# A change to a kernel

A Trainium2 kernel in raw Bass. Each change is traced through the code before it is run; then its result is given, and at the end why.

## The inputs

From the reference program:

~~~python
D_MODEL = 1024
BATCH = 1
SEQ = 256
DEPTH = 1
DEC_BATCH = 1
DEC_SEQ = 512
PAST_LEN = 128
GRID_W = 64
N_MEM = 256
ATT_HEADS = 8
ATT_KV_HEADS = 2
HEAD_DIM = 64
ATT_WIDTH = ATT_HEADS * HEAD_DIM
KV_WIDTH = ATT_KV_HEADS * HEAD_DIM
Q_BLOCK = 128
ROPE_THETA = 10000.0
ROPE_AXIS_DIM = HEAD_DIM // 2
CONV_WIDTH = D_MODEL - ATT_WIDTH
CONV_KSIZE = 31
MIX_WIDTH = ATT_WIDTH + CONV_WIDTH
IN_WIDTH = ATT_WIDTH + 2 * KV_WIDTH + 2 * CONV_WIDTH
MEM_HEADS = 4
MEM_HEAD_DIM = D_MODEL // MEM_HEADS
N_GROUPS = 4
EXPERTS_PER_GROUP = 8
N_EXPERTS = N_GROUPS * EXPERTS_PER_GROUP
TOP_K = 2
D_EXPERT = 256
LN_EPS = 1e-5
RMS_EPS = 1e-6
DEEPNORM_ALPHA = (2.0 * DEPTH) ** 0.25
DEEPNORM_BETA = (8.0 * DEPTH) ** -0.25
kernel_name = 'hybrid_bidir_encoder_gqa_conformer_hmoe'
~~~

The reference program's inputs, by name, type and shape:

~~~text
x_prompt: float32 [1, 256, 1024]
x_sample: float32 [1, 512, 1024]
mem_prompt: float32 [1, 256, 1024]
mem_sample: float32 [1, 256, 1024]
ln_in_g: float32 [1024]
ln_in_b: float32 [1024]
ln_mem_g: float32 [1024]
ln_mem_b: float32 [1024]
w_in: float32 [1, 1024, 1792]
q_norm_g: float32 [1, 64]
k_norm_g: float32 [1, 64]
conv_w: float32 [1, 31, 512]
conv_b: float32 [1, 512]
conv_ln_g: float32 [1, 512]
conv_ln_b: float32 [1, 512]
w_mix_out: float32 [1, 1024, 1024]
ln1_g: float32 [1, 1024]
ln1_b: float32 [1, 1024]
w_cq: float32 [1, 1024, 1024]
w_ck: float32 [1, 1024, 1024]
w_cv: float32 [1, 1024, 1024]
w_co: float32 [1, 1024, 1024]
ln2_g: float32 [1, 1024]
ln2_b: float32 [1, 1024]
w_router_g: float32 [1, 1024, 4]
b_router_g: float32 [1, 4]
w_router_e: float32 [1, 4, 1024, 8]
b_router_e: float32 [1, 4, 8]
w_e_gate: float32 [1, 32, 1024, 256]
w_e_up: float32 [1, 32, 1024, 256]
w_e_down: float32 [1, 32, 256, 1024]
ln3_g: float32 [1, 1024]
ln3_b: float32 [1, 1024]
~~~

## The kernel

This version passes the check below. Parts that the changes do not touch are left out, as marked.

~~~python
from contextlib import ExitStack
import concourse.bass as bass
from concourse import mybir
F32 = mybir.dt.float32
BF16 = mybir.dt.bfloat16
I32 = mybir.dt.int32
U32 = mybir.dt.uint32
ALU = mybir.AluOpType
ACT = mybir.ActivationFunctionType
AX = mybir.AxisListType
P = 128
D = 1024
KC = D // P
SEQS = ((0, 256), (256, 512))
T = sum(n for _, n in SEQS)
NT = T // P
# ... lines 17 to 45 left out
def weight_slabs(w_in, w_mix, w_ck, w_cv, w_cq, w_co):
    return [("a", w_in[:, 768:1280]), ("g", w_in[:, 1280:1792]), ("q", w_in[:, 0:512]), ("kv", w_in[:, 512:768]),
# ... lines 48 to 51 left out
            ("co0", w_co[:, 0:512]), ("co1", w_co[:, 512:1024])]
# ... lines 53 to 65 left out
            for i in range(length // P):
                out.append((n, s, h, i, N_MEM))
            n += 1
    return out
SELF, CROSS = self_units(), cross_units()
QKV_ORDER = [("q", 0), ("q", 1), ("kv", 0), ("kv", 1)] + [(what, i) for i in range(2, NT) for what in ("q", "kv")]
S_AHEAD = 3
STEPS = len(SELF) // 2
GQ = 2 * P
QKT_AT = {3: (2, 3), 6: (4, 5)}
CK_AT = {k: n for n, k in enumerate((0, 1, 2, 3, 4, 5, 6, 7, 8, 10, 11, 13, 14, 15, 16, 17))}
MIX_AT = {19 + n: n for n in range(8)}
# ... lines 78 to 84 stand in the diff
def expert_blocks():
    blocks = [("pair", n, n + 1) for n in range(0, FIXED, 2)]
    ranks, pos = [], FIXED
    nxt = {"B": 0, "M": RANK_CAP.index(128), "P": RANK_CAP.index(64)}
    for what in MIX:
        if what == "P":
            blocks.append(("pair", pos, pos + 1))
        else:
            blocks += [("one", pos, half) for half in range(2 if what == "B" else 1)]
        for _ in range(2 if what == "P" else 1):
            ranks.append(nxt[what])
            nxt[what] += 1
# ... lines 97 to 111 left out
def plan_banks():
    place, used, turn = {}, [0] * 8, {}
    def take(kind, key):
        banks = {"mm": (0, 1, 2, 3), "tr": (4, 5), "pv": (6, 7), "first": (4, 5, 6, 7)}[kind]
        b = banks[turn.get(kind, 0) % len(banks)]
        turn[kind] = turn.get(kind, 0) + 1
        place[key] = (b, used[b])
        used[b] += 1
    for i in range(NT):
        for j in range(2):
            take("first", ("hT", 0, i, j))
    for i in range(MT):
        for j in range(2):
            take("tr", ("mT", i, j))
    for c in range(CC):
        for s in range(2):
            take("mm", ("a", c, s))
            take("mm", ("g", c, s))
    for what, i in QKV_ORDER:
        take("mm", (what, i))
    turn["mm"] += turn["mm"] % 2
    for key in ("qT", "kT"):
        turn["tr"] += turn["tr"] % 2
    def qk(i):
        take("tr", ("qT", i))
        take("tr", ("kT", i))
    qk(0)
    qk(1)
    for k in range(STEPS + 3):
        if k < STEPS:
            take("mm", ("sS", 2 * k))
            take("mm", ("sS", 2 * k + 1))
        if 2 <= k < STEPS + 2:
            take("tr", ("sT", 2 * k - 4))
            take("tr", ("sT", 2 * k - 3))
        if k >= 4 and k % 2 == 0:
            take("pv", ("sO", (k - 4) // 2))
        for i in QKT_AT.get(k, ()):
            qk(i)
        if CK_AT.get(k, 1) % 2 == 0:
            take("pv", ("ck", CK_AT[k] // 2))
        if MIX_AT.get(k, 1) % 2 == 0:
            take("pv", ("mix", *divmod(MIX_AT[k] // 2, 2)))
        for what, at in (("mean", MEAN_AT), ("var", VAR_AT)):
            if k == at:
                take("mm", (what, 0))
                take("mm", (what, 1))
    for a, term in MIX_TERMS:
        take("mm", ("mx", a, term))
    for i in range(MT):
        for j in range(2):
            take("tr", ("hT", 1, i, j))
    for term in TERMS:
        for i in range(MT // 2):
            take("mm", ("cv", term, i))
    for i in range(MT, NT):
        for j in range(2):
            take("tr", ("hT", 1, i, j))
    for term in TERMS:
        for c in range(CQ_CHUNKS):
            take("mm", ("cq", term, c))
    for u in range(len(CROSS)):
        take("mm", ("xS", u))
        take("tr", ("xT", u))
    for n in range(CROSS[-1][0] + 1):
        for j in range(2):
            take("pv", ("xO", n, j))
# ... lines 179 to 187 stand in the diff
    take("pv", "route")
    for key in ("rank", "count", "counts", "order", "caps"):
        take("mm", key)
    take("tr", "firstD")
    for key in ("firstA", "firstB"):
        take("pv", key)
    for key in ("base", "list"):
        place[key] = (7, used[7])
        used[7] += 1
    return place, used
def encoder(nc, x, mem, w_slabs, lnp, ln_cols, rope_cos, rope_sin, q_gain, k_gain, cpar_dram, w_router, b_router,
            w_gate, w_up, w_down, y):
# ... lines 200 to 204 left out
    with ExitStack() as ctx:
# ... lines 206 to 217 left out
        memx = sb("memx", [P, 2 * D])
        hTv = hT[:, :].rearrange("p (k t) -> p k t", k=KC)
# ... lines 220 to 240 left out
        rtmp = [memx[:, 640 * n:640 * (n + 1)].rearrange("p (h d) -> p h d", h=NQK) for n in range(2)]
# ... lines 242 to 246 left out
        cstd = memx[:, 0:T]
# ... lines 248 to 250 left out
        mxS = {f"S{n + 1}": memx[:, 512 * n:512 * (n + 1)].rearrange("p (k t) -> p k t", k=4) for n in range(4)}
        def mx_rows(a):
            return [[catv[:, 4 * k:4 * k + 4, i * P:(i + 1) * P] for k in range(2)] for i in (2 * a + 3, 2 * a + 2)]
        cv_at = [(slab_names.index(f"cv{j}") % 3) for j in range(2)]
        cvB = [[ring[:, cv_at[j], 2048 * k:2048 * (k + 1)] for j in range(2)] for k in range(2)]
        cvT = {"T1": cvB[0][1], "T2": cat[:, 2048:4096], "T3": cat[:, 0:2048], "T4": cvB[1][0]}
        cvA = [[mT[k][:, :, N_MEM * h:N_MEM * (h + 1)] for k in range(2)] for h in range(2)]
        cvS = {name: a.rearrange("p (k t) -> p k t", k=4) for name, a in
               (("S1", cat[:, 4096:5120]), ("S2", cat[:, 5120:6144]), ("S3", memx[:, 0:1024]), ("S4", memx[:, 1024:2048]))}
        def cv_out(h, j, i):
            return vm[:, MT // 2 * h + i, 512 * j:512 * (j + 1)]
        co_at = [(slab_names.index(f"co{j}") % 3) for j in range(2)]
        coB = [[ring[:, co_at[j], 2048 * k:2048 * (k + 1)] for j in range(2)] for k in range(2)]
# ... lines 264 to 271 stand in the diff
        cqA = [[ring[:, cq_at[j], 2048 * k:2048 * (k + 1)] for k in range(2)] for j in range(2)]
        cqS = {"S1": ring[:, 3 - sum(cq_at), 0:2048], "S2": ring[:, 3 - sum(cq_at), 2048:4096],
               "S3": cqA[1][0], "S4": cqA[0][1]}
        cqB = [[hTv[:, 4 * k:4 * k + 4, TH * h:TH * (h + 1)] for h in range(2)] for k in range(2)]
        cqT = {"T1": cqB[0][1]}
        for name, a in (("T2", early[:, 4 * TH:8 * TH]), ("T3", early[:, 0:4 * TH]),
                        ("T4", scr[:, 2 * T:2 * T + 4 * TH])):
            cqT[name] = a.rearrange("p (k t) -> p k t", k=4)
        def cq_out(j, half, c):
            return catv[:, CQ_CHUNKS * j + c, TH * half:TH * (half + 1)]
        PTP = [hT[:, 2048 * n:2048 * (n + 1)].rearrange("p (h k t) -> p h k t", h=2, k=4) for n in range(2)]
        sprob = [hT[:, 4096 + 512 * n:4096 + 512 * (n + 1)] for n in range(4)]
        PT = [early[:, 2048 * n:2048 * (n + 1)].rearrange("p (k t) -> p k t", k=4) for n in range(2)]
        prob = [memx[:, 512 * n:512 * (n + 1)] for n in range(4)]
        mrow = [memx[:, D * n:D * (n + 1)] for n in range(2)]
# ... lines 287 to 293 left out
        act_g = [memx[:, 256 * n:256 * (n + 1)] for n in range(2)]
        hid = [memx[:, 512 + 256 * n:512 + 256 * (n + 1)] for n in range(2)]
        hidT = [memx[:, 1024 + 256 * n:1024 + 256 * (n + 1)].rearrange("p (k t) -> p k t", k=2) for n in range(2)]
# ... lines 297 to 302 left out
        before = sb("before", [P, P])
# ... lines 304 to 396 left out
        combined, cv_combined, co_combined = sem("combined"), sem("cv_combined"), sem("co_combined")
# ... lines 398 to 419 left out
        block = ctx.enter_context(nc.Block())
        def full(eng, key):
            b, n = place[key]
            eng.wait_ge(bank_full[b], n + 1)
            return ps[:, b, :]
        def was_read(eng, key):
            b, n = place[key]
            eng.wait_ge(bank_free[b], n + 1)
        def later(n):
            return not isinstance(n, int) or n >= 1
        def free(key):
            return bank_free[place[key][0]]
# ... lines 432 to 438 stand in the diff
            eng.wait_ge(slab_in[n % 3], 16 * sum(3 if slab_names[m] in ("mix0", "mix1") else 1
                                                 for m in range(n % 3, n + 1, 3)))
            return n % 3
        LN_X = list(range(NT))
        LN_M = [LN_X[-1] + 1 + i for i in range(MT)]
# ... lines 444 to 450 stand in the diff
        def gains(n):
            return hats(n) - len(FOLD)
        def dones(n):
            return n + 1 - len(FOLD)
        @block.sync
        def _(sp):
            def bcast(v):
                return v.rearrange("(a d) -> a d", a=1).to_broadcast([P, v.shape[0]])
            def load_gb(n):
                sp.dma_start(gb[:, 0, :], bcast(lnp[2 * n])).then_inc(gb_in, 16)
                sp.dma_start(gb[:, 1, :], bcast(lnp[2 * n + 1])).then_inc(gb_in, 16)
            def chunks(w, in_dram=False):
# ... lines 463 to 520 left out
            def load_d(b, e):
                sp.dma_start(wd[b], w_down[bass.ds(e, 1)].rearrange("e (p k) f -> p (e k f)", p=P)).then_inc(wd_in[b], 16)
            def expert(n):
                if n < FIXED:
                    return n
                c = 1 + 2 * LIST + RANK_AT[n - FIXED]
                return sp.value_load(ctl[0:1, c:c + 1], min_val=0, max_val=NE - 1)
            load_gu(0, 0)
            load_gu(2, 2)
            for i in range(NT):
                if i == 2:
                    full(sp, ("co7", CO_PAIRS - 1, TERMS[-1]))
                    load_d(0, 0)
# ... lines 534 to 540 stand in the diff
            full(sp, "route")
            load_d(3, 3)
            load_gu(4, 4)
            sp.wait_ge(scratch_done, 1)
            load_gu(5, 5)
            sp.wait_ge(order_ready, 1)
            for what, n in load_order():
                if what == "gu":
                    sp.wait_ge(gu_full, LAST_BLOCK[n - GU_SLOTS] + 1)
                    load_gu(n % GU_SLOTS, expert(n))
                else:
                    sp.wait_ge(down_full, LAST_BLOCK[n - D_SLOTS] + 1)
                    load_d(n % D_SLOTS, expert(n))
# ... lines 554 to 571 left out
            for i in range(NT):
                sp.wait_ge(ln_done, dones(LN_3[i]))
                sp.dma_start(y[i * P:(i + 1) * P, :], hres[:, i, :]).then_inc(y_out, 16)
            sp.wait_ge(y_out, 16 * NT)
        def ln_rows(n):
# ... lines 577 to 582 left out
            for ns in (LN_2, LN_3):
                if n in ns:
                    return hres[:, ns.index(n), :], gb[:, 0, :], gb[:, 1, :]
        def gb_wait(eng, n):
            if n in LN_1:
                eng.wait_ge(gb1_in, 32)
            else:
                eng.wait_ge(gb_in, 32 * (1 + [n in ns for ns in (LN_2, LN_3)].index(True)))
        def pool_coef(pool, n, link):
            pool.wait_ge(ln_stats, n + 1)
            if n - 2 in SHORT:
                pool.wait_ge(ln_done, dones(n - 2))
            elif n >= 2:
# ... lines 596 to 600 left out
        def pool_gain(pool, n):
            if n in SHORT or n in FOLD:
# ... lines 603 to 607 left out
        def act_hat(act, n):
            if n in SHORT:
                return
            rows, _, _ = ln_rows(n)
            act.wait_ge(ln_coef, n + 1)
            nc.scalar.activation(rows, rows, ACT.Identity, bias=lnc[:, n % 2, 1:2],
                                 scale=lnc[:, n % 2, 0:1]).then_inc(ln_hat, 1)
        def dve_stats(dve, n, link):
            rows, _, _ = ln_rows(n)
            if n >= 2:
                dve.wait_ge(ln_coef, n - 1)
            for j in range(2):
                last = nc.vector.bn_stats(stats[:, n % 2, j, :], rows[:, 512 * j:512 * (j + 1)])
            link(last)
            nc.vector.bn_aggr(mv[:, n % 2, :], stats[:, n % 2, :, :]).then_inc(ln_stats, 1)
            if n in SHORT:
                dve.wait_ge(ln_stats, n + 1)
        def dve_bias(dve, n, link):
            rows, g, b = ln_rows(n)
            gb_wait(dve, n)
            if n in SHORT:
                link(nc.vector.scalar_tensor_tensor(out=rows, in0=rows, scalar=mv[:, n % 2, 0:1], in1=g,
                                                    op0=ALU.subtract, op1=ALU.mult))
                dve.wait_ge(ln_coef, n + 1)
                nc.vector.scalar_tensor_tensor(out=rows, in0=rows, scalar=lnc[:, n % 2, 0:1], in1=b,
                                               op0=ALU.mult, op1=ALU.add).then_inc(ln_done, 1)
                return
            dve.wait_ge(ln_gain, gains(n))
            nc.vector.tensor_tensor(rows, rows, b, ALU.add).then_inc(ln_done, 1)
        @block.gpsimd
        def _(pool):
# ... lines 639 to 732 left out
            norms(LN_2, lag=0)
# ... lines 734 to 761 left out
            def scatter(j):
                if j >= 2:
                    pool.wait_ge(rows_out[j % 2], 16 * (j // 2))
                row_index(j, 1, sidx[j % 2], sidx_ready)
                pool.wait_ge(yo_a, j + 1)
                pool.wait_ge(yo_d, j + 1)
                rows_from(j % 2)
            def col(c):
                return tab[:, bass.ds(2 * c, 1)], tab[:, bass.ds(2 * c + 1, 1)]
            pool.wait_ge(route_dve, 5)
            for k in range(2):
                g.tensor_scalar(held[k][:, :, 0, :], pick[k].rearrange("p t g e -> p t (g e)"), ecol, None,
# ... lines 774 to 780 stand in the diff
            pool.wait_ge(order_ready, 1)
            for m in range(NSB):
                if m + 2 < NSB:
                    gather(m + 2)
                if m >= 1:
                    scatter(m - 1)
                if m == 2:
                    pool.wait_ge(table_init, 16)
                    for k in range(2):
                        pool.wait_ge(slots_ready, k + 1)
                        for i in range(NT):
                            g.indirect_dma_start(table_dram, bass.IndirectOffsetOnAxis(ap=slots[:, k, i:i + 1], axis=0),
# ... lines 793 to 821 left out
            norms(LN_3)
        @block.scalar
        def _(act):
# ... lines 825 to 829 left out
            def rows_T(layer, i):
                for j in range(2):
                    key = ("hT", layer, i, j)
                    bank = full(act, key)
                    dst = (catv if layer == 2 else hTv)[:, 4 * j:4 * j + 4, i * P:(i + 1) * P]
                    a.activation(dst, bank.rearrange("p (k t) -> p k t", k=4), ACT.Copy).then_inc(free(key), 1)
            def first_T(i):
# ... lines 837 to 839 left out
                for k in range(4):
                    last = a.activation(hTv[:, k, i * P:(i + 1) * P], bank[:, k * P:(k + 1) * P], ACT.Identity,
# ... lines 842 to 862 left out
            act_hat(act, LN_X[0])
            act_hat(act, LN_X[1])
            first_T(0)
            first_T(1)
            for n in LN_X[2:]:
                act_hat(act, n)
# ... lines 869 to 872 left out
            act_hat(act, LN_M[0])
            act_hat(act, LN_M[1])
# ... lines 875 to 880 left out
            act_hat(act, LN_M[2])
            act_hat(act, LN_M[3])
# ... lines 883 to 907 left out
            def exps(kind, units, u0):
                done = []
                def head_out(n):
                    s, h = next((s, h) for m, s, h, _, _ in units if m == n)
                    t0, length = SEQS[s]
                    for j in range(2):
                        key = ("xO", n, j)
                        bank = full(act, key)
                        a.activation(hTv[:, 2 * h + j, t0:t0 + length], bank[:, 0:length],
                                     ACT.Copy).then_inc(free(key), 1)
                for u, (n, s, h, i, width) in enumerate(units):
                    last = u - S_AHEAD - 2
                    if last >= 0 and units[last][0] != units[last + 1][0]:
                        head_out(units[last][0])
                        done.append(units[last][0])
# ... lines 923 to 929 left out
                for n in range(units[-1][0] + 1):
                    if n not in done:
# ... lines 932 to 994 left out
            act_hat(act, LN_1[0])
            act_hat(act, LN_1[1])
            mix_first(1)
            for i in (0, 2):
                rows_T(1, i)
                rows_T(1, i + 1)
                act_hat(act, LN_1[i + 2])
                act_hat(act, LN_1[i + 3])
            for i in range(MT // 2):
                bank = full(act, ("cv", "P1", i))
                a.activation(cv_out(0, 1, i), bank, ACT.Copy).then_inc(free(("cv", "P1", i)), 1)
            for i in range(MT, NT):
                rows_T(1, i)
            for c in range(CQ_CHUNKS):
                key = ("cq", "P1", c)
# ... lines 1010 to 1027 stand in the diff
                was_read(act, ("hT", 2, i, 1))
                a.activation(hres[:, i, :], hres[:, i, :], ACT.Copy, scale=ALPHA).then_inc(scaled, 1)
            act.wait_ge(route_dve, 1)
            a.activation(gex, gex, ACT.Exp).then_inc(route_exp, 1)
            act.wait_ge(route_dve, 2)
            a.activation(ev, ev, ACT.Exp).then_inc(route_exp, 1)
            def block_act_T(j, b):
                act.wait_ge(rowsT_full, j + 1)
                a.activation(xT[b][:, 0:4, :], ps[:, 4, :].rearrange("p (k t) -> p k t", k=4),
                             ACT.Copy).then_inc(rowsT_a, 1)
            def block_act(j, b):
                act.wait_ge(gu_full, j + 1)
                if not isinstance(j, int) or j >= 2:
# ... lines 1041 to 1063 left out
            for n in LN_3:
                act_hat(act, n)
        @block.vector
        def _(dve):
# ... lines 1068 to 1073 left out
            def x_stats(n):
                dve.wait_ge(x_in[n], 16)
                dve_stats(dve, n, link)
            def first_T(i):
# ... lines 1078 to 1080 left out
                for k in range(4):
                    last = v.tensor_scalar(hTv[:, 4 + k, i * P:(i + 1) * P], bank[:, k * P:(k + 1) * P],
# ... lines 1083 to 1093 left out
            def mem_rows(ns):
                for n in ns:
                    i = LN_M.index(n)
                    dve.wait_ge(mem_in[i % 2], 16 * (i // 2 + 1))
                    dve_stats(dve, n, link)
# ... lines 1099 to 1167 left out
            def co_weights(n):
                h = slice(1024 * (n % 2), 1024 * (n % 2) + 1024)
                slab_wait(dve, "co0")
                slab_wait(dve, "co1")
                if n < 2:
                    v.tensor_tensor(coT["T3"][:, h], coB[1][1][:, h], coB[0][1][:, h], ALU.subtract).then_inc(co_combined, 1)
                else:
                    dve.wait_ge(co_combined, 2)
                    v.tensor_tensor(coT["T2"][:, h], coT["T3"][:, h], coB[0][0][:, h], ALU.add).then_inc(co_combined, 1)
# ... lines 1177 to 1226 left out
            def residual(key, i, j):
                bank = full(dve, key)
                rows = hres[:, i, 512 * j:512 * (j + 1)]
                return v.scalar_tensor_tensor(out=rows, in0=rows, scalar=ALPHA, in1=bank, op0=ALU.mult, op1=ALU.add)
            for k in range(STEPS + 3):
# ... lines 1232 to 1241 left out
                if MIX_AT.get(k - 1, 0) % 2 == 1:
                    dve.wait_ge(resid_done, NT)
                    i, j = divmod(MIX_AT[k - 1] // 2, 2)
                    residual(("mix", i, j), i, j).then_inc(free(("mix", i, j)), 1)
# ... lines 1246 to 1264 left out
            residual(("mix", 1, 1), 1, 1).then_inc(free(("mix", 1, 1)), 1)
            def half_row(i, j):
                return hres[:, i, 512 * j:512 * (j + 1)]
            def with_residual(i, j, term_sum):
                return v.scalar_tensor_tensor(out=half_row(i, j), in0=half_row(i, j), scalar=ALPHA, in1=term_sum,
                                              op0=ALU.mult, op1=ALU.add)
            def mix_rows(a, n):
# ... lines 1272 to 1274 left out
                elif n == 2:
                    dve.wait_ge(mx_combined, 1 + 8 * a)
                    ins = v.tensor_tensor(mxS["S2"], mxS["S1"], A11, ALU.subtract)
                elif n == 3:
# ... lines 1279 to 1283 left out
            def mix_term(a, term):
# ... lines 1285 to 1289 left out
                if term == "P2":
# ... lines 1291 to 1293 left out
                elif term == "P6":
# ... lines 1295 to 1297 left out
                elif term == "P7":
# ... lines 1299 to 1302 left out
                elif term == "P4":
                    add(e, 0).then_inc(f, 1)
                elif term == "P5":
# ... lines 1306 to 1316 left out
            dve_stats(dve, LN_1[0], link)
            dve_stats(dve, LN_1[1], link)
# ... lines 1319 to 1327 left out
            mix_term(0, "P2")
            mix_term(1, "P2")
            dve.wait_ge(mx_combined, 4)
            v.tensor_tensor(mxT["T4"], mxB[1][0], mxT["T2"], ALU.subtract).then_inc(mx_combined, 1)
            mix_term(0, "P6")
            v.tensor_tensor(mxT["T1"], mxB[0][1], mxB[0][0], ALU.subtract).then_inc(mx_combined, 1)
            dve_bias(dve, LN_1[0], link)
            mix_term(0, "P7")
            dve_bias(dve, LN_1[1], link)
            mix_term(0, "P4")
            mix_term(0, "P5")
            for n in (1, 2, 3):
                mix_rows(1, n)
            dve_stats(dve, LN_1[2], link)
            mix_term(0, "P3")
            mix_rows(1, 4)
            dve_stats(dve, LN_1[3], link)
            mix_term(1, "P6")
            mix_term(1, "P7")
            dve_bias(dve, LN_1[2], link)
            mix_term(1, "P4")
            dve_bias(dve, LN_1[3], link)
            mix_term(1, "P5")
            dve_stats(dve, LN_1[4], link)
            mix_term(1, "P3")
            dve_stats(dve, LN_1[5], link)
# ... lines 1354 to 1361 left out
            dve_bias(dve, LN_1[-2], link)
            dve_bias(dve, LN_1[-1], link)
# ... lines 1364 to 1369 left out
            for i in range(MT // 2):
                was_read(dve, ("cv", "P1", i))
                cv_sum("P2", cv_out(0, 0, i), cv_out(0, 1, i), i).then_inc(free(("cv", "P2", i)), 1)
            v.tensor_tensor(cvT["T4"], cvB[1][0], cvT["T2"], ALU.subtract).then_inc(cv_combined, 1)
            for i in range(MT // 2):
                cv_sum("P6", cv_out(0, 1, i), cv_out(0, 1, i), i).then_inc(free(("cv", "P6", i)), 1)
            for i in range(MT // 2):
                was_read(dve, ("cv", "P6", i))
                cv_sum("P7", cv_out(1, 1, i), cv_out(0, 1, i), i).then_inc(free(("cv", "P7", i)), 1)
            for i in range(MT // 2):
                was_read(dve, ("cv", "P7", i))
                cv_sum("P4", cv_out(1, 0, i), cv_out(1, 1, i), i).then_inc(free(("cv", "P4", i)), 1)
            for i in range(MT // 2):
                was_read(dve, ("cv", "P4", i))
                cv_sum("P5", cv_out(1, 1, i), cv_out(1, 1, i), i)
                cv_sum("P5", cv_out(0, 1, i), cv_out(0, 1, i), i).then_inc(free(("cv", "P5", i)), 1)
            for i in range(MT // 2):
                was_read(dve, ("cv", "P5", i))
                cv_sum("P3", cv_out(0, 1, i), cv_out(0, 1, i), i).then_inc(free(("cv", "P3", i)), 1)
# ... lines 1389 to 1402 left out
            def cq_sum(term, out, other, c):
                return v.scalar_tensor_tensor(out=out, in0=full(dve, ("cq", term, c))[:, 0:TH], scalar=MHD ** -0.5,
                                              in1=other, op0=ALU.mult, op1=ALU.add)
            for c in range(CQ_CHUNKS):
                was_read(dve, ("cq", "P1", c))
                cq_sum("P2", cq_out(0, 0, c), cq_out(0, 1, c), c).then_inc(free(("cq", "P2", c)), 1)
            v.tensor_tensor(cqS["S4"], cqA[0][1], cqS["S2"], ALU.subtract).then_inc(combined, 1)
            for c in range(CQ_CHUNKS):
                cq_sum("P6", cq_out(0, 1, c), cq_out(0, 1, c), c).then_inc(free(("cq", "P6", c)), 1)
            for c in range(CQ_CHUNKS):
                was_read(dve, ("cq", "P6", c))
                cq_sum("P7", cq_out(1, 1, c), cq_out(0, 1, c), c).then_inc(free(("cq", "P7", c)), 1)
            for c in range(CQ_CHUNKS):
                was_read(dve, ("cq", "P7", c))
                cq_sum("P4", cq_out(1, 0, c), cq_out(1, 1, c), c).then_inc(free(("cq", "P4", c)), 1)
            for c in range(CQ_CHUNKS):
                was_read(dve, ("cq", "P4", c))
                cq_sum("P5", cq_out(1, 1, c), cq_out(1, 1, c), c)
                cq_sum("P5", cq_out(0, 1, c), cq_out(0, 1, c), c).then_inc(free(("cq", "P5", c)), 1)
            for c in range(CQ_CHUNKS):
                was_read(dve, ("cq", "P5", c))
                cq_sum("P3", cq_out(0, 1, c), cq_out(0, 1, c), c).then_inc(free(("cq", "P3", c)), 1)
            softmax("x", CROSS, STEPS)
            def row_sums(a, part):
# ... lines 1427 to 1437 stand in the diff
            def term_sum(a, term):
                e, l = 2 * a, 2 * a + 1
                f = free(("co7", a, term))
                if term == "P2":
                    was_read(dve, ("co7", a, "P1"))
                    link(with_residual(l, 0, coU[a]))
                    add_term(a, term, l, 0).then_inc(f, 1)
                elif term == "P6":
                    v.tensor_tensor(coU[a], full(dve, ("co7", a, term)), coU[a], ALU.add).then_inc(f, 1)
                    was_read(dve, ("co7", a, term))
                    link(with_residual(l, 1, coU[a]))
                elif term == "P7":
                    v.tensor_tensor(coV[a], full(dve, ("co7", a, term)), coU[a], ALU.add).then_inc(f, 1)
                    was_read(dve, ("co7", a, term))
                    with_residual(e, 0, coV[a])
                    link(with_residual(e, 1, coV[a]))
                elif term == "P4":
                    add_term(a, term, e, 0).then_inc(f, 1)
                elif term == "P5":
                    add_term(a, term, e, 1)
                    add_term(a, term, l, 1).then_inc(f, 1)
                    was_read(dve, ("co7", a, term))
                else:
                    add_term(a, term, l, 1).then_inc(f, 1)
                    was_read(dve, ("co7", a, term))
            for j in range(2):
                was_read(dve, ("xO", CROSS[-1][0], j))
            row_sums(0, 0)
            row_sums(0, 1)
            v.tensor_tensor(coT["T4"], coB[1][0], coT["T2"], ALU.subtract).then_inc(co_combined, 1)
            v.tensor_tensor(coT["T1"], coB[0][1], coB[0][0], ALU.subtract).then_inc(co_combined, 1)
            for term in TERMS[1:6]:
                term_sum(0, term)
            dve_stats(dve, LN_2[0], link)
            term_sum(0, "P3")
            row_sums(1, 0)
            dve_stats(dve, LN_2[1], link)
            row_sums(1, 1)
            term_sum(1, "P2")
            dve_bias(dve, LN_2[0], link)
            term_sum(1, "P6")
            term_sum(1, "P7")
            dve_bias(dve, LN_2[1], link)
            term_sum(1, "P4")
# ... lines 1482 to 1497 stand in the diff
            v.tensor_tensor(lg, bank[:, 0:NT * NR].rearrange("p (t n) -> p t n", t=NT),
                            br.rearrange("p (a n) -> p a n", a=1).to_broadcast([P, NT, NR]),
                            ALU.add).then_inc(free("route"), 1)
            was_read(dve, "route")
            dve.wait_ge(route_const, 21)
            def over(a, n):
                return a.rearrange("p (t a) -> p t a", a=1).to_broadcast([P, NT, n])
            def along(a, n):
                return a.rearrange("p (a e) -> p a e", a=1).to_broadcast([P, NT, n])
            def first_max(vals, n, top, mask, tmp, out):
                link(v.tensor_reduce(top, vals, AX.X, ALU.max))
                link(v.tensor_tensor(mask, vals, over(top, n), ALU.is_equal))
# ... lines 1510 to 1646 left out
            for m in range(NSB):
# ... lines 1648 to 1656 left out
                elif m == 1:
                    late_weights()
                elif m == 2:
# ... lines 1660 to 1679 left out
            for k, n in enumerate(LN_3):
# ... lines 1681 to 1684 left out
                dve_stats(dve, n, link)
                if k >= 2:
                    dve_bias(dve, LN_3[k - 2], link)
            for n in LN_3[-2:]:
                dve_bias(dve, n, link)
        @block.tensor
        def _(pe):
# ... lines 1692 to 1697 left out
            def done(key, last):
                last.then_inc(bank_full[place[key][0]], 1)
            def slab(name):
                w = w_slabs[slab_names.index(name)][1].shape[1]
                return ring[:, slab_wait(pe, name), 0:KC * w].rearrange("p (k c) -> p k c", k=KC)
            def product(key, out_of, lhs, rhs):
                bank = claim(key)
                for k in range(KC):
                    last = t.matmul(out_of(bank), lhs(k), rhs(k), start=(k == 0), stop=(k == KC - 1))
                return last
            def rows_T(layer, i, rows, n):
                if n in FOLD:
                    pe.wait_ge(ln_hat, hats(n))
                else:
                    pe.wait_ge(ln_done, dones(n))
                for j in range(2):
                    key = ("mT", i, j) if layer == "m" else ("hT", layer, i, j)
                    bank = claim(key)
                    for c in range(4):
                        last = t.transpose(bank[:, c * P:(c + 1) * P], rows[:, (4 * j + c) * P:(4 * j + c + 1) * P],
                                           ident[:, :])
                    done(key, last)
            def gates(c, s):
                t0, length = SEQS[s]
                for name, w in (("a", wa), ("g", wg)):
                    last = product((name, c, s), lambda k: k[:, 0:length], lambda k: w[:, k, c * P:(c + 1) * P],
                                   lambda k: hTv[:, k, t0:t0 + length])
                    done((name, c, s), last)
            pe.wait_ge(const_ready, 1)
            for i in range(2):
                rows_T(0, i, hres[:, i, :], LN_X[i])
# ... lines 1729 to 1733 left out
            for i in range(2, NT):
                rows_T(0, i, hres[:, i, :], LN_X[i])
# ... lines 1736 to 1738 left out
            wa, wg = slab("a"), slab("g")
            gates(1, 0)
            gates(1, 1)
            for i in range(2):
                rows_T("m", i, mrow[i], LN_M[i])
# ... lines 1744 to 1747 left out
            for i in range(2, MT):
                rows_T("m", i, mrow[i % 2], LN_M[i])
            def qk_T(i):
# ... lines 1751 to 1754 left out
                done(("qT", i), last)
                bank = claim(("kT", i))
                last = t.transpose(bank[:, 0:P], raw[i][:, PAIRS * P:(PAIRS + 1) * P], ident[:, :])
                done(("kT", i), last)
            wq, wkv = slab("q"), slab("kv")
            for what, i in QKV_ORDER:
                w, n = {"q": (wq, 512), "kv": (wkv, 256)}[what]
                last = product((what, i), lambda k: k[:, 0:n], lambda k: hTv[:, k, i * P:(i + 1) * P],
                               lambda k: w[:, k, :])
                done((what, i), last)
            def attention(kind, units, u0):
                def scores(u):
                    n, s, h, i, width = units[u]
                    bank = claim((kind + "S", u))
                    if u == SEQS[0][1] // P * MHEADS:
                        for c in range(CQ_CHUNKS):
                            was_read(pe, ("cq", "P3", c))
# ... lines 1772 to 1775 left out
                    done((kind + "S", u), last)
                def turn(u):
# ... lines 1778 to 1782 left out
                    done((kind + "T", u), last)
                def values(n):
                    if n == 0:
                        for i in range(MT // 2):
                            was_read(pe, ("cv", "P3", i))
# ... lines 1788 to 1792 left out
                    for j in range(2):
# ... lines 1794 to 1801 left out
                        done(key, last)
# ... lines 1803 to 1816 left out
            def self_scores(k):
                for u in (2 * k, 2 * k + 1):
# ... lines 1819 to 1823 left out
                    done(("sS", u), last)
            def self_turn(k):
                for u in (2 * k, 2 * k + 1):
# ... lines 1827 to 1831 left out
                    done(("sT", u), last)
            def self_values(g):
# ... lines 1834 to 1843 left out
                done(("sO", g), last)
            def memory_keys(n):
                c, half = divmod(n, 2)
                bank = claim(("ck", c)) if half == 0 else ps[:, place[("ck", c)][0], :]
                w = slab(f"ck{c // 4}")
# ... lines 1849 to 1851 left out
                if half == 1:
                    done(("ck", c), last)
            def early_mix(n):
# ... lines 1855 to 1860 left out
                w = slab(f"mix{j}")
# ... lines 1862 to 1864 left out
                if half == 1:
                    done(key, last)
            def channel_mean(what):
                for s, (t0, length) in enumerate(SEQS):
# ... lines 1869 to 1878 left out
                    done((what, s), last)
# ... lines 1880 to 1905 left out
            wm = [slab("mix0"), slab("mix1")]
# ... lines 1907 to 1909 left out
            def mx_term(a, term, rows, w):
# ... lines 1911 to 1913 left out
                done(("mx", a, term), last)
            def h1_T(i):
                rows_T(1, i, hres[:, i, :], LN_1[i])
            for a in range(2):
                (A11, A12), _ = mx_rows(a)
                mx_term(a, "P1", A11, mxB[0][0])
                mx_term(a, "P2", A12, mxB[1][0])
            for a in range(2):
                (A11, A12), (A21, A22) = mx_rows(a)
                pe.wait_ge(mx_combined, (4, 10)[a])
                mx_term(a, "P6", mxS["S2"], mxT["T2"])
                pe.wait_ge(mx_combined, (5, 11)[a])
                mx_term(a, "P7", mxS["S3"], mxT["T3"])
                if a == 0:
                    pe.wait_ge(mx_combined, 7)
                mx_term(a, "P4", A22, mxT["T4"])
                if a == 0:
                    pe.wait_ge(mx_combined, 8)
                mx_term(a, "P5", mxS["S1"], mxT["T1"])
# ... lines 1933 to 1935 left out
                mx_term(a, "P3", mxS["S4"], mxB[1][1])
# ... lines 1937 to 1940 left out
            def cv_term(term, rows, w):
                wk = w.rearrange("p (k c) -> p k c", k=4)
                for i in range(MT // 2):
# ... lines 1944 to 1946 left out
                    done(("cv", term, i), last)
            slab_wait(pe, "cv0")
            cv_term("P1", cvA[0][0], cvB[0][0])
            cv_term("P2", cvA[0][1], cvB[1][0])
            pe.wait_ge(cv_combined, 4)
            cv_term("P6", cvS["S2"], cvT["T2"])
            pe.wait_ge(cv_combined, 5)
            cv_term("P7", cvS["S3"], cvT["T3"])
            pe.wait_ge(cv_combined, 8)
            cv_term("P4", cvA[1][1], cvT["T4"])
            cv_term("P5", cvS["S1"], cvT["T1"])
            slab_wait(pe, "cv1")
            cv_term("P3", cvS["S4"], cvB[1][1])
            for i in range(MT, NT):
                rows_T(1, i, hres[:, i, :], LN_1[i])
# ... lines 1962 to 1964 left out
            def cq_term(term, w, rows):
                wk = w.rearrange("p (k c) -> p k c", k=4)
                for c in range(CQ_CHUNKS):
                    bank = claim(("cq", term, c))
# ... lines 1969 to 1971 left out
                    done(("cq", term, c), last)
            cq_term("P1", cqA[0][0], cqB[0][0])
            cq_term("P2", cqA[0][1], cqB[1][0])
            pe.wait_ge(combined, 4)
            cq_term("P6", cqS["S2"], cqT["T2"])
            pe.wait_ge(combined, 5)
            cq_term("P7", cqS["S3"], cqT["T3"])
            pe.wait_ge(combined, 6)
            cq_term("P4", cqA[1][1], cqT["T4"])
            pe.wait_ge(combined, 7)
            cq_term("P5", cqS["S1"], cqT["T1"])
            pe.wait_ge(combined, 8)
            cq_term("P3", cqS["S4"], cqB[1][1])
            for term in ("P2", "P4"):
# ... lines 1986 to 1992 stand in the diff
                for j in range(2):
                    was_read(pe, ("hT", 2, i, j))
                for k in range(KC):
                    last = t.matmul(logits[:, i * NR:(i + 1) * NR], catv[:, k, i * P:(i + 1) * P], wr[:, k, :],
                                    start=(k == 0), stop=(k == KC - 1))
                return last
            pe.wait_ge(small_in, 32)
            logits = claim("route")
            def co_term(a, term, rows, w):
                bank, wk = claim(("co7", a, term)), w.rearrange("p (k c) -> p k c", k=4)
                for k in range(4):
                    last = t.matmul(bank, rows[:, k, :], wk[:, k, :], start=(k == 0), stop=(k == 3))
                done(("co7", a, term), last)
            def h2_T(i):
                rows_T(2, i, hres[:, i, :], LN_2[i])
            for a in range(CO_PAIRS):
# ... lines 2009 to 2037 stand in the diff
            route(4)
            h2_T(NT - 1)
            done("route", route(NT - 1))
            pe.wait_ge(route_dve, 4)
            bank = claim("rank")
            t.matmul(bank[:, 0:NT * NE], before_h[:, :], both.rearrange("p t e -> p (t e)"), start=True, stop=False)
            for i in range(NT - 1):
                m = NT - 1 - i
                last = t.matmul(bank[:, (i + 1) * NE:NT * NE].rearrange("p (t e) -> p t e", t=m), ones_h[:, :],
                                both[:, i:i + 1, :].to_broadcast([P, m, NE]), start=False, stop=(m == 1))
            done("rank", last)
            def first(m):
# ... lines 2050 to 2059 left out
                done(key, last)
# ... lines 2061 to 2063 left out
            done("count", last)
# ... lines 2065 to 2067 left out
            done("counts", last)
# ... lines 2069 to 2072 left out
            done("order", last)
# ... lines 2074 to 2076 left out
            done("caps", last)
            first(1)
            first(2)
            def late_base():
                pe.wait_ge(counts_in, 1)
                last = t.matmul(ps[0:NE, 7, 0:1], before[0:NE, 0:NE], blocksc[0:NE], start=True, stop=True)
                done("base", last)
            def late_list():
# ... lines 2085 to 2089 left out
                done("list", last)
# ... lines 2091 to 2145 left out
            for m in range(NSB):
# ... lines 2147 to 2155 left out
                elif m == 2:
# ... lines 2157 to 2225 left out
~~~

## The check

Each version is built for the chip and then run in the instruction-level simulator with its race detector on. The run must end, and the outputs must be finite and agree with the reference within bounds. A version can fail by a data race, a semaphore race, a deadlock, NaN or inf, wrong values, a read of memory that it has not written, or a refusal by the build. The simulator fills memory that was never written with NaN and refuses most reads of bytes that still belong to an earlier tile.

## Change 1, to the kernel above

~~~diff
--- before.py
+++ after.py
@@ -78,7 +78,8 @@
 MEAN_AT, VAR_AT = 9, 12
 TERMS = ("P1", "P2", "P6", "P7", "P4", "P5", "P3")
 CQ_CHUNKS = KC // 2
-CO_PAIRS = 2
+CO_PAIRS = 3
+CO_ROWS = (4, 10, 14)
 MIX_TERMS = [(a, term) for a in range(2) for term in TERMS[:2]] + [(a, term) for a in range(2) for term in TERMS[2:]]
 CO_WEIGHTS_AT = {10: 0, 12: 1, 14: 2, 16: 3}
 TH = T // 2
@@ -179,9 +180,6 @@
     for a in range(CO_PAIRS):
         for term in TERMS:
             take("mm", ("co7", a, term))
-    for i in range(2 * CO_PAIRS, NT):
-        for j in range(2):
-            take("mm", ("co", i, j))
     for i in range(NT):
         for j in range(2):
             take("tr", ("hT", 2, i, j))
@@ -264,8 +262,8 @@
         co3 = 3 - sum(co_at)
         coT = {"T3": ring[:, co3, 0:2048], "T2": ring[:, co3, 2048:4096], "T4": early[:, 4096:6144], "T1": early[:, 6144:8192]}
         coS = {f"S{n + 1}": scr[:, 4096 + 512 * n:4608 + 512 * n].rearrange("p (k t) -> p k t", k=4) for n in range(4)}
-        coU = [memx[:, 1024 * a:1024 * a + 512] for a in range(CO_PAIRS)]
-        coV = [memx[:, 1024 * a + 512:1024 * a + 1024] for a in range(CO_PAIRS)]
+        coU = [memx[:, 1024 * (a % 2):1024 * (a % 2) + 512] for a in range(CO_PAIRS)]
+        coV = [memx[:, 1024 * (a % 2) + 512:1024 * (a % 2) + 1024] for a in range(CO_PAIRS)]
         def co_rows(a):
             return [[hTv[:, 4 * k:4 * k + 4, i * P:(i + 1) * P] for k in range(2)] for i in (2 * a + 1, 2 * a)]
         cq_at = [(slab_names.index(f"cq{j}") % 3) for j in range(2)]
@@ -432,7 +430,7 @@
         slab_last = {"a": ("a", CC - 1, 1), "g": ("g", CC - 1, 1), "q": ("q", NT - 1), "kv": ("kv", NT - 1)}
         for j in range(2):
             slab_last |= {f"mix{j}": (("mx", 0, "P5"), ("mx", 1, "P3"))[j], f"ck{j}": ("ck", 4 * j + 3), f"cv{j}": ("cv", "P4", MT // 2 - 1),
-                          f"cq{j}": ("cq", "P3", CQ_CHUNKS - 1), f"co{j}": ("co", NT - 1, j)}
+                          f"cq{j}": ("cq", "P3", CQ_CHUNKS - 1), f"co{j}": ("co7", CO_PAIRS - 1, "P3")}
         slab_last["cv1"] = ("cq", "P5", CQ_CHUNKS - 1)
         def slab_wait(eng, name):
             n = slab_names.index(name)
@@ -444,7 +442,7 @@
         LN_1 = [LN_M[-1] + 1 + i for i in range(NT)]
         LN_2 = [LN_1[-1] + 1 + i for i in range(NT)]
         LN_3 = [LN_2[-1] + 1 + i for i in range(NT)]
-        SHORT = (LN_2[-1], LN_3[-1])
+        SHORT = (LN_2[-2], LN_2[-1], LN_3[-1])
         FOLD = LN_X + LN_M
         def hats(n):
             return n + 1 - len([m for m in SHORT if m <= n])
@@ -534,7 +532,7 @@
                     load_gu(1, 1)
                 sp.wait_ge(ln_done, dones(LN_2[i]))
                 sp.dma_start(h2_dram[i * P:(i + 1) * P, :], hres[:, i, :]).then_inc(h2_stored, 16)
-            full(sp, ("co", NT - 1, 1))
+            full(sp, ("co7", CO_PAIRS - 1, "P3"))
             load_d(1, 1)
             load_gu(3, 3)
             load_d(2, 2)
@@ -774,7 +772,7 @@
                                 ALU.mult).then_inc(low_ready, 1)
             pool.wait_ge(h2_stored, 16 * NT)
             pool.wait_ge(tabs_done, 1)
-            full(pool, ("co", NT - 1, 1))
+            full(pool, ("co7", CO_PAIRS - 1, "P3"))
             gather(0)
             gather(1)
             pool.wait_ge(tabs_done, 3)
@@ -1010,18 +1008,21 @@
                 bank = full(act, key)
                 a.activation(cq_out(0, 1, c), bank[:, 0:TH], ACT.Copy, scale=MHD ** -0.5).then_inc(free(key), 1)
             exps("x", CROSS, STEPS)
-            for a2 in range(CO_PAIRS):
+            def first_term(a2):
                 bank = full(act, ("co7", a2, "P1"))
+                if a2 >= 2:
+                    act.wait_ge(co_combined, 6 * a2)
                 a.activation(coU[a2], bank, ACT.Copy).then_inc(free(("co7", a2, "P1")), 1)
+            first_term(0)
+            first_term(1)
             act_hat(act, LN_2[0])
             act_hat(act, LN_2[1])
             rows_T(2, 0)
             rows_T(2, 1)
+            first_term(2)
             act_hat(act, LN_2[2])
             act_hat(act, LN_2[3])
-            rows_T(2, 2)
-            act_hat(act, LN_2[4])
-            for i in range(3, NT):
+            for i in range(2, NT):
                 rows_T(2, i)
             act.wait_ge(h2_stored, 16 * NT)
             for i in range(NT):
@@ -1427,11 +1428,11 @@
                 (A11, A12), (A21, A22) = co_rows(a)
                 if part == 0:
                     v.tensor_tensor(coS["S1"], A21, A22, ALU.add).then_inc(co_combined, 1)
-                    dve.wait_ge(co_combined, 5 + 6 * a)
+                    dve.wait_ge(co_combined, CO_ROWS[a] + 1)
                     v.tensor_tensor(coS["S2"], coS["S1"], A11, ALU.subtract).then_inc(co_combined, 1)
                     return
                 v.tensor_tensor(coS["S3"], A11, A21, ALU.subtract).then_inc(co_combined, 1)
-                dve.wait_ge(co_combined, 6 + 6 * a)
+                dve.wait_ge(co_combined, CO_ROWS[a] + 2)
                 v.tensor_tensor(coS["S4"], A12, coS["S2"], ALU.subtract).then_inc(co_combined, 1)
             def add_term(a, term, i, j):
                 return v.tensor_tensor(half_row(i, j), half_row(i, j), full(dve, ("co7", a, term)), ALU.add)
@@ -1482,16 +1483,20 @@
             term_sum(1, "P5")
             dve_stats(dve, LN_2[2], link)
             term_sum(1, "P3")
+            row_sums(2, 0)
             dve_stats(dve, LN_2[3], link)
-            for k in range(2 * CO_PAIRS, NT):
-                for j in range(2):
-                    residual(("co", k, j), k, j).then_inc(free(("co", k, j)), 1)
-                    if k == 4:
-                        dve_bias(dve, LN_2[2 + j], link)
-                    was_read(dve, ("co", k, j))
-                dve_stats(dve, LN_2[k], link)
-                if k == 4:
-                    dve_bias(dve, LN_2[4], link)
+            row_sums(2, 1)
+            term_sum(2, "P2")
+            dve_bias(dve, LN_2[2], link)
+            term_sum(2, "P6")
+            term_sum(2, "P7")
+            dve_bias(dve, LN_2[3], link)
+            term_sum(2, "P4")
+            term_sum(2, "P5")
+            dve_stats(dve, LN_2[4], link)
+            term_sum(2, "P3")
+            dve_stats(dve, LN_2[5], link)
+            dve_bias(dve, LN_2[4], link)
             dve_bias(dve, LN_2[-1], link)
             dve.wait_ge(small_in, 32)
             bank = full(dve, "route")
@@ -1986,7 +1991,8 @@
                 for c in range(CQ_CHUNKS):
                     was_read(pe, ("cq", term, c))
             attention("x", CROSS, len(SELF))
-            wo = [slab("co0"), slab("co1")]
+            slab("co0")
+            slab("co1")
             for j in range(2):
                 was_read(pe, ("xO", CROSS[-1][0], j))
             def route(i):
@@ -2009,29 +2015,25 @@
                 (A11, A12), (A21, A22) = co_rows(a)
                 co_term(a, "P1", A11, coB[0][0])
                 co_term(a, "P2", A12, coB[1][0])
-                pe.wait_ge(co_combined, 6 + 6 * a)
+                pe.wait_ge(co_combined, CO_ROWS[a] + 2)
                 co_term(a, "P6", coS["S2"], coT["T2"])
-                pe.wait_ge(co_combined, 7 + 6 * a)
+                pe.wait_ge(co_combined, CO_ROWS[a] + 3)
                 co_term(a, "P7", coS["S3"], coT["T3"])
                 if a == 0:
                     pe.wait_ge(co_combined, 9)
                 else:
-                    h2_T(0)
+                    h2_T(2 * a - 2)
                 co_term(a, "P4", A22, coT["T4"])
                 if a == 0:
                     pe.wait_ge(co_combined, 10)
+                elif a == 2:
+                    route(0)
+                    route(1)
                 co_term(a, "P5", coS["S1"], coT["T1"])
-                pe.wait_ge(co_combined, 8 + 6 * a)
+                pe.wait_ge(co_combined, CO_ROWS[a] + 4)
                 co_term(a, "P3", coS["S4"], coB[1][1])
-            h2_T(1)
-            for i in range(2 * CO_PAIRS, NT):
-                for j in range(2):
-                    last = product(("co", i, j), lambda k: k, lambda k: hTv[:, k, i * P:(i + 1) * P],
-                                   lambda k: wo[j][:, k, :])
-                    done(("co", i, j), last)
-                    if j == 0:
-                        route(i - 4)
-                h2_T(i - 2)
+                if a >= 1:
+                    h2_T(2 * a - 1)
             route(2)
             h2_T(NT - 2)
             route(3)
~~~

### Trace

1. The diff, hunk by hunk.
- `CO_PAIRS` goes 2 to 3, and `CO_ROWS = (4, 10, 14)` is new.
- `plan_banks` drops four `("co", i, j)` keys; "mm" banks 0-3 hold 21 `co7` keys.
- `coU`, `coV` index memx by `a % 2`.
- `slab_last` for co0/co1 and the SP and Pool `full` waits name `("co7", 2, "P3")`.
- `SHORT` gains `LN_2[-2]`.
- ACT gets `first_term`, with `co_combined >= 12` for pair 2; `act_hat(LN_2[4])` goes.
- `row_sums` and PE use `CO_ROWS` thresholds.
- DVE replaces the plain residual loop by pair 2.
- PE replaces the plain products, moves `route(0)`, `route(1)`, `h2_T(1..3)`, and discards the `slab` results.

2. Do the `co_combined` numbers match the increments? `co_weights(0..3)` give 4. Pair 0: S1 5, S2 6, S3 7, S4 8; T4 9, T1 10. Pair 1: S1 11, S2 12, S3 13, S4 14. Pair 2: S1 15, S2 16, S3 17, S4 18. DVE waits 5/6, 11/12, 15/16, each directly covering the S1 or S2 it reads. PE waits 6/7/8, 12/13/14, 16/17/18 for S2, S3, S4. The old step of 6 would have been wrong for pair 2, and the tuple corrects it. Only DVE increments this semaphore.

3. Can `row_sums(2, ...)` overwrite S buffers still being read? S1 is read by P5(1), S4 by P3(1). `row_sums(2, 0)` follows `term_sum(1, "P3")`, whose `full(dve, ("co7", 1, "P3"))` comes after all pair 1 matmuls. The Trainium skill page on TensorE says matmuls complete in program order, so S1 to S4 are free. T1 to T4 are only read by pair 2; T4 and T1 sit at early[4096:8192].

4. Who could overwrite T1 to T4, the co slabs or hT rows 4 and 5 while pair 2 runs? SP at `i == 2` waits `full(sp, ("co7", CO_PAIRS - 1, TERMS[-1]))`, now P3 of pair 2, before `load_d(0, 0)` and `load_gu(1, 1)`. The later loads and Pool's `gather(0)` also wait for this P3. `load_gu(0, 0)` and `load_gu(2, 2)` were already allowed during pairs using the same T and slab bytes. Their addresses are left out.

5. Is coU[0] free when ACT writes it for pair 2? `coU[2]` is memx[0:512], the same as `coU[0]`. Its last pair 0 reader is in `term_sum(0, "P7")`, which reads coU[0], increments `f`, and is followed by `was_read(dve, ("co7", 0, "P7"))`. The 12th increment is S2 of `row_sums(1, 0)`, issued after that wait. ACT waits `6 * 2 = 12`, so the overwrite is ordered. The earlier DVE write of coU[0] in P6 is covered too.

6. coV[0], memx[512:1024], is rewritten by DVE in `term_sum(2, "P7")`. Its old readers are DVE's two `with_residual` calls of pair 0, the second inside `link`, far earlier in the FIFO. `act_g`, `hid` in memx come in after routing, which needs all LN_2 rows and hence the end of pair 2's use.

7. Bank order. Number `co7` keys 0 to 20; each claim needs the key four back freed. P1(2), key 14, needs P7(1); P2(2) needs P4(1); P6(2) needs P5(1); P7(2), key 17, needs P3(1); P4(2), key 18, needs P1(2), freed by `first_term(2)`; P5(2) needs P2(2); P3(2), key 20, needs P6(2). All frees are issued by DVE or ACT, and PE order equals `TERMS`.

8. Is there a cycle through `first_term(2)`? On ACT it follows `rows_T(2, 1)`, which needs PE's `h2_T(1)`. That stands after P3(1) and before P1(2), and needs `dve_bias(LN_2[1])`, issued before `term_sum(1, "P4")`. P1(2) then needs only P7(1) freed. ACT proceeds, then takes hats 2 and 3. DVE's `term_sum(2, "P2")` needs `first_term(2)`, then `dve_bias(LN_2[2])` needs hat 2 and Pool's gain. PE reaches P7(2) without that bias and stops at `h2_T(2)` until it is done. DVE consumes P6, P7, then bias 3, then P4 after PE issues it. No cycle.

9. Does SP block others? It stores rows 0 and 1, then waits for P3(2). ACT's `h2_stored` wait comes after every `rows_T`; Pool's is after routing. P3(2) needs neither.

10. Does the wider `SHORT` keep its counts? `hats` subtracts every SHORT member at or below n, and `act_hat` returns for those same members, so hats for LN_3[0] drop by two on both sides. `pool_gain` skips them and `gains` derives from `hats`. `ln_done` is incremented once in either path, so `dones` is unchanged.

11. Is lnc slot reuse safe for LN_3[0], whose n-2 is LN_2[4]? `if n - 2 in SHORT: pool.wait_ge(ln_done, dones(n - 2))` holds Pool until the bias that reads it is done. The mv slot is reread by DVE in `dve_bias(LN_2[4])`, inside `link`, which waits for that read; `dve_stats` waited on its own `ln_stats`, and the LN_3[0] write to that slot is later on DVE, behind the `link`. The intervening LN_2[5] stats use the other parity. `ln_coef >= n + 1` covers the lnc read.

12. Rows before statistics: row 4 is finished by P5, which ends with `was_read`, then `dve_stats(LN_2[4])`. Row 5 is finished by P3 with `was_read`, then `dve_stats(LN_2[5])`. `co_rows(2)` gives tiles 5 and 4, matching e=4 and l=5, so the residual destinations fit.

13. Route order: `route(0)` and `route(1)` follow `h2_T(2)`; each waits `was_read` of its rows, and ACT ran both before `first_term(2)`. The logits bank is a pv bank, apart from the co terms. `h2_T` runs 0,1,2,3,4,5, matching the "tr" plan, and the `route` calls still cover 0 to 5.

14. The 21 keys replace 18, so rank, count, counts, order and caps rotate by three banks. Their printed uses go through `claim` and `place`, and `used` is returned. The block phase's first bank waits are left out.

15. The riskiest new access is ACT's write of coU[0], closed by `act.wait_ge(co_combined, 6 * a2)` at 12. Remaining exposure is unseen bank waits and slightly different rounding in rows 4 and 5 before top-2 routing. No fault follows from the printed lines, so the forecast is a pass.

Verdict before the run: it passes the check (chance of passing: 86 in 100).

### Result

The version passed the check. It also gave the right result on a Trainium2 chip.

## Why change 1 passed

A near version deadlocked:

~~~text
DeadlockException: Deadlock detected!
simulate(): machine quiescent with 21 timeline(s) still parked — deadlock:
  core 0 I-122: parked on SemWait { wait: SyncWait { sync_type: semaphore, id: 100, ant_name: Some("bank_full0"), wait_mode: sem_ge_imm, wait_value: Some(46), wait_reg: None }, receive_overhead_ns: 0 }
  core 0 I-1469: parked on SemWait { wait: SyncWait { sync_type: semaphore, id: 136, ant_name: Some("ln_stats"), wait_mode: sem_ge_imm, wait_value: Some(20), wait_reg: None }, receive_overhead_ns: 8 }
[cut]
~~~

From that version to this one:

~~~diff
--- before.py
+++ after.py
@@ -80,4 +80,5 @@
 CQ_CHUNKS = KC // 2
 CO_PAIRS = 3
+CO_ROWS = (4, 10, 14)
 MIX_TERMS = [(a, term) for a in range(2) for term in TERMS[:2]] + [(a, term) for a in range(2) for term in TERMS[2:]]
 CO_WEIGHTS_AT = {10: 0, 12: 1, 14: 2, 16: 3}
@@ -1428,9 +1429,9 @@
                 if part == 0:
                     v.tensor_tensor(coS["S1"], A21, A22, ALU.add).then_inc(co_combined, 1)
-                    dve.wait_ge(co_combined, 5 + 6 * a)
+                    dve.wait_ge(co_combined, CO_ROWS[a] + 1)
                     v.tensor_tensor(coS["S2"], coS["S1"], A11, ALU.subtract).then_inc(co_combined, 1)
                     return
                 v.tensor_tensor(coS["S3"], A11, A21, ALU.subtract).then_inc(co_combined, 1)
-                dve.wait_ge(co_combined, 6 + 6 * a)
+                dve.wait_ge(co_combined, CO_ROWS[a] + 2)
                 v.tensor_tensor(coS["S4"], A12, coS["S2"], ALU.subtract).then_inc(co_combined, 1)
             def add_term(a, term, i, j):
@@ -2015,7 +2016,7 @@
                 co_term(a, "P1", A11, coB[0][0])
                 co_term(a, "P2", A12, coB[1][0])
-                pe.wait_ge(co_combined, 6 + 6 * a)
+                pe.wait_ge(co_combined, CO_ROWS[a] + 2)
                 co_term(a, "P6", coS["S2"], coT["T2"])
-                pe.wait_ge(co_combined, 7 + 6 * a)
+                pe.wait_ge(co_combined, CO_ROWS[a] + 3)
                 co_term(a, "P7", coS["S3"], coT["T3"])
                 if a == 0:
@@ -2030,5 +2031,5 @@
                     route(1)
                 co_term(a, "P5", coS["S1"], coT["T1"])
-                pe.wait_ge(co_combined, 8 + 6 * a)
+                pe.wait_ge(co_combined, CO_ROWS[a] + 4)
                 co_term(a, "P3", coS["S4"], coB[1][1])
                 if a >= 1:
~~~

The delicate place is the `co_combined` count for the third pair. The rule comes from the code: an engine's wait on a count that it alone raises must not ask for more than the increments issued ahead of it. `co_weights` gives 4. Pair 0's S1 to S4 reach 8, T4 and T1 reach 10, and pair 1's S1 to S4 reach 14. T4 and T1 are made once, so pair 2 starts only 4 above pair 1's start of 10, not 6. `CO_ROWS = (4, 10, 14)` states these starts.

The near version kept `5 + 6 * a`. That gives the same values, 5 and 11, for pairs 0 and 1, but 17 for pair 2. S1 of `row_sums(2, 0)` only brings the count to 15, and DVE alone raises it, so DVE stops before S2.

The next DVE call is `dve_stats(dve, LN_2[3], link)`. With six x rows, four memory rows and six LN_1 rows, LN_2[3] is n = 19, and Pool's `pool.wait_ge(ln_stats, n + 1)` then asks for 20. That matches the printed `ln_stats` park at 20. The `bank_full0` park at 46 is likely a wait for a matmul that PE never issued; the message does not name it.

With `CO_ROWS[a] + 1`, the wait is 15, met by S1.

The trace in hindsight. The forecast was right. Step 2 decided it: it counted 4, 10 and 14 before each pair's S1 and said the step of 6 fails for pair 2, as the near run confirms. Step 8 excluded a cycle through `first_term(2)`.

Step 10 is false in "hats for LN_3[0] drop by two": the change adds one member, `LN_2[-2]`, so the count drops by one (two are now subtracted where one was). The rest of that step stands.

Step 7 rests on the left-out body of `claim`, step 4 on unprinted load addresses, and steps 6 and 14 partly on left-out later phases. The simulator pass and the chip result settle these doubts for this version, along with step 15's rounding doubt.

To carry over. When a loop over groups gains a trip, recount every semaphore threshold from the actual increments, separating those made once from those made per group; a formula linear in the index can fit the first two trips and deadlock on the third.
